# A change to a kernel

A Trainium2 kernel in raw Bass. Each change is traced through the code before it is run; then its result is given, and at the end why.

## The inputs

From the reference program:

~~~python
D_MODEL = 1024
BATCH = 1
SEQ = 256
DEPTH = 2
DEC_BATCH = 8
DEC_SEQ = 1
PAST_LEN = 2048
PAGE_SIZE = 128
MIX_WIDTH = D_MODEL
HG_WIDTH = 3 * D_MODEL // 8
HG_DK = 64
HG_DV = 64
HG_HEADS = HG_WIDTH // HG_DV
RET_WIDTH = 3 * D_MODEL // 8
RET_DV = 64
RET_HEADS = RET_WIDTH // RET_DV
RET_DK = RET_DV // 2
RET_QK = RET_HEADS * RET_DK
S5_WIDTH = MIX_WIDTH - HG_WIDTH - RET_WIDTH
S5_GROUP = 16
S5_GROUPS = S5_WIDTH // S5_GROUP
S5_STATE = 64
D_FF = 4 * D_MODEL
IN_WIDTH = 4 * HG_WIDTH + 2 * RET_QK + 2 * RET_WIDTH + S5_WIDTH
CHUNK = 16
ROPE_BASE = 10000.0
EPS = 1e-5
ALPHA = (2.0 * DEPTH) ** 0.25
BETA = (8.0 * DEPTH) ** -0.25
kernel_name = "hymba_hgrn2_retnet_s5_deepnorm_step"
~~~

The reference program's inputs, by name, type and shape:

~~~text
x_prompt: float32 [1, 256, 1024]
x_sample: float32 [8, 1, 1024]
state_hgrn: float32 [2, 8, 6, 64, 64]
state_ret: float32 [2, 8, 6, 32, 64]
state_s5_re: float32 [2, 8, 16, 64]
state_s5_im: float32 [2, 8, 16, 64]
w_in: float32 [2, 1024, 2944]
hgrn_lb_logits: float32 [2, 384]
hgrn_norm_w: float32 [2, 64]
ret_norm_w: float32 [2, 384]
s5_log_dt: float32 [2, 16]
s5_a_re: float32 [2, 16, 64]
s5_a_im: float32 [2, 16, 64]
s5_b_re: float32 [2, 16, 64, 16]
s5_b_im: float32 [2, 16, 64, 16]
s5_c_re: float32 [2, 16, 16, 64]
s5_c_im: float32 [2, 16, 16, 64]
s5_d: float32 [2, 256]
s5_glu_w: float32 [2, 256, 256]
s5_glu_b: float32 [2, 256]
w_out: float32 [2, 1024, 1024]
ln1_w: float32 [2, 1024]
ln1_b: float32 [2, 1024]
w_up: float32 [2, 1024, 4096]
w_down: float32 [2, 4096, 1024]
ln2_w: float32 [2, 1024]
ln2_b: float32 [2, 1024]
~~~

## The kernel

This version passes the check below. Parts that the changes do not touch are left out, as marked.

~~~python
from contextlib import ExitStack
import numpy as np
import concourse.bass as bass
from concourse import mybir
ALU = mybir.AluOpType
ACT = mybir.ActivationFunctionType
F32 = mybir.dt.float32
F32R = mybir.dt.float32r
U8 = mybir.dt.uint8
DEPTH = 2
D_MODEL = 1024
SEQ = 256
NSAMP = 8
PAST_LEN = 2048
T = SEQ + NSAMP
KT = D_MODEL // 128
HEADS = 6
DV = 64
HG_FT = HEADS * DV // 128
# ... lines 20 to 36 left out
DOWN_B = UP_B + FF_TILES // 2
N_CHUNKS = DOWN_B + 2 * KT
# ... lines 39 to 52 left out
N_TILES = tile_index(N_CHUNKS - 1) + 1
# ... lines 54 to 66 left out
N_CV = _at
MATS = 512 + 512 + 512 + 512
PLAN = [{c: [] for c in range(N_CHUNKS)} for _ in range(DEPTH)]
def _plan(step, *names, layers=range(DEPTH)):
    for layer in layers:
        PLAN[layer][step] += names
S5_FROM = (11, 2)
LATER = (2, 0)
TABLES_AT = UP_B + 11
PIECES = (2, 3, 3, 2, 2, 2, 2, 2, 2)
TABLE_STEPS = len(PIECES)
FIRST_UNITS = 10
ROT_AT = 4
_plan(10, *[("s5_tab_in", 0, _t) for _t in range(4)], layers=(0,))
_plan(11, *[("s5_tab_near", 0, _h) for _h in range(2)], layers=(0,))
for _l in range(DEPTH):
    _plan(S5_FROM[_l], ("s5_sel",), layers=(_l,))
    _plan(S5_FROM[_l] + 1, ("s5_in", 0), layers=(_l,))
    _plan(S5_FROM[_l] + 2, ("s5_in", 1), layers=(_l,))
# ... lines 86 to 95 stand in the diff
    _plan((18, 10)[_l], ("glu", 0), ("glu", 1), layers=(_l,))
    _plan(15 + _s, ("hg_far", 0), ("hg_far", 1), layers=(_l,))
    _plan(16, ("tr_rk", 0), ("tr_rk", 1), ("ret_score", 0), ("ret_score", 1), layers=(_l,))
    _plan(16 + _s, ("tr_hkd", 0), ("tr_hkd", 1), layers=(_l,))
    _plan(17, ("ret_score", 2), ("ret_score", 3), layers=(_l,))
    _plan(18, ("tr_rv_sample",), ("tr_rk_sample",), ("tr_rv", 0), ("tr_rv", 1), ("ret_score", 4), ("ret_score", 5), layers=(_l,))
    _plan(17 + _s, ("hg_o_sample",), ("hg_o", 0), ("hg_o", 1), ("hg_o", 2), ("hg_state",), layers=(_l,))
    _plan(19 + _s, ("hg_ms",), layers=(_l,))
    if _l:
        _plan(21, ("hg_rs", 0), ("hg_rs", 1), ("hg_rs", 2), layers=(_l,))
_plan(20, ("ret_kv", 0), ("ret_kv", 1), ("ret_o", 0), ("ret_o", 1), ("ret_o", 2), ("ret_state",))
_plan(21, ("ret_o_sample",))
_plan(22, ("ret_mu", 0), ("ret_mu", 1), ("ret_mu", 2))
_plan(22, ("hg_rs", 0), ("hg_rs", 1), ("hg_rs", 2), layers=(0,))
_plan(OUT0, ("ret_var",), ("ret_rs", 0), ("ret_rs", 1), ("ret_rs", 2))
for _k in range(KT - 2):
    _plan(OUT0 + _k + 2, ("ln_mu_part", 0, _k))
    _plan(DOWN_B + 2 * _k + 3, ("ln_mu_part", 1, _k))
_plan(UP_A - 1, ("ln1_mu",), ("ln1_var",))
for _l in range(DEPTH - 1):
# ... lines 116 to 122 stand in the diff
for _at in UNIT_ORDER:
    if _at[1][0] not in BY_ROW_TILE:
        UNITS_DONE[_at] = len(UNITS_DONE) + 1
MIX_BANKS = 4
BLOCK = 32
PACKED_LEVELS = 5
def build(nc, xT, weights, vectors, matrices, constants, level_masks, state_hg, state_rt, state_s5,
          y_out, hg_p_out, rt_p_out, s5_p_out, hg_s_out, rt_s_out, s5_s_out):
    with ExitStack() as ctx:
        def sb(name, shape, dt=F32):
            return ctx.enter_context(nc.sbuf_tensor(name, shape, dt))
        def sem(name):
            return ctx.enter_context(nc.semaphore(name))
# ... lines 136 to 147 left out
        masks = sb("masks", [128, PACKED_LEVELS, BLOCK], U8)
# ... lines 149 to 160 left out
        near_packed = sb("near_packed", [128, 2, 2 * HG_FT, BLOCK])
        V_tok = sb("V_tok", [128, 2, 2, 384])
        head_sd = sb("head_sd", [128, 2, 3, HEADS])
        with ExitStack() as mixers:
            def msb(name, shape, dt=F32):
                return mixers.enter_context(nc.sbuf_tensor(name, shape, dt))
            scratch = msb("scratch", [128, 8448])
            Kg = msb("Kg", [128, HG_FT, T])
            Qg = msb("Qg", [128, HG_FT, T])
# ... lines 170 to 174 left out
            late = msb("late", [128, 5760])
        with ExitStack() as mlp:
            def fsb(name, shape, dt=F32):
                return mlp.enter_context(nc.sbuf_tensor(name, shape, dt))
            h_high = fsb("h_high", [128, FF_HALF, T], F32R)
            h_low = fsb("h_low", [128, FF_HALF, T], F32R)
            relu = fsb("relu", [128, 2, T])
            h_full = fsb("h_full", [128, 2, T])
        def flat(a, b):
            return scratch[:, a:b]
# ... lines 185 to 191 stand in the diff
        P1, P2, P3 = flat(0, 512), flat(512, 1024), flat(1024, 1536)
        U_step = flat(1536, 2048).rearrange("p (q s k) -> p q s k", q=4, s=2)
        s5_end = flat(2048, 3072).rearrange("p (r j k) -> p r j k", r=2, j=S5_TILES)
        s5tmp = flat(0, 256).rearrange("p (i r j t) -> p i r j t", i=2, r=2, j=S5_TILES)
        U_wide = flat(8192, 8256).rearrange("p (h q t) -> p h q t", h=2, q=4)
# ... lines 197 to 201 left out
        kdec = [flat(3840 + 1536 * i, 4608 + 1536 * i).rearrange("p (a b) -> p a b", a=3) for i in range(2)]
# ... lines 203 to 244 left out
        unit_done = sem("unit_done")
        unit_free = [sem(f"unit_free{i}") for i in range(MIX_BANKS)]
        level_done = [sem(f"level_done{h}") for h in range(2)]
        far_done = [sem(f"far_done{h}") for h in range(2)]
        score_done = [sem(f"score_done{h}") for h in range(2)]
        y5_done, y5_free = sem("y5_done"), sem("y5_free")
# ... lines 251 to 285 left out
        first_ready = sem("first_ready")
# ... lines 287 to 292 left out
        s5end_ready = sem("s5end_ready")
        xss_ready = sem("xss_ready")
        q_ready = sem("q_ready")
        dec_ready = sem("dec_ready")
# ... lines 297 to 310 left out
        lnc_ready = sem("lnc_ready")
        lns_ready = sem("lns_ready")
        ln_ready = sem("ln_ready")
        hfull_ready = sem("hfull_ready")
        h_ready = sem("h_ready")
# ... lines 316 to 322 stand in the diff
            return UNIT_AT[l, name]
        def wait_unit(eng, l, name):
            if name[0] == "hg_level":
                r, h = name[1:]
                eng.wait_ge(level_done[h], 7 * l + r + 1)
            elif name[0] == "hg_far":
                eng.wait_ge(far_done[name[1]], l + 1)
            elif name[0] == "ret_score":
                eng.wait_ge(score_done[name[1] % 2], 3 * l + name[1] // 2 + 1)
            else:
                eng.wait_ge(unit_done, UNITS_DONE[l, name])
        def bank(l, name):
            return mix_bank[unit_index(l, name) % MIX_BANKS]
        def unit_freed(l, name):
            return unit_free[unit_index(l, name) % MIX_BANKS]
        def need(eng, s, n):
            if n > 0:
                eng.wait_ge(s, n)
        def wait_low(eng, n):
            eng.wait_ge(low_ready, n + 1)
        def dense_tile(eng, l, c):
            eng.wait_ge(chunk_done, l * N_CHUNKS + c + 1)
            g = l * N_TILES + tile_index(c)
            return stream_bank[g % STREAM_BANKS][:, 0:T], tile_free[g % STREAM_BANKS]
        block = ctx.enter_context(nc.Block())
        @block.sync
        def _(sp):
            sp.dma_start(vecs[:, :, :], vectors).then_inc(vecs_loaded, 16)
            for n in range(DEPTH * N_CHUNKS):
# ... lines 352 to 355 left out
                sp.dma_start(w_raw[:, n % RAW_SLOTS, :], weights[n // N_CHUNKS, n % N_CHUNKS]).then_inc(raw_loaded[n % RAW_SLOTS], 16)
# ... lines 357 to 359 left out
        @block.gpsimd
        def _(pool):
            def load_states(l):
                pool.dma_start(S_hg[:, :, :, :], state_hg[l]).then_inc(states_loaded, 16)
                pool.dma_start(S_rt[:, :, :, :], state_rt[l]).then_inc(states_loaded, 16)
            def own_block(l, i):
                pool.wait_ge(vs_ready, 2 * l + i // 3 + 1)
                if i == 0:
                    pool.wait_ge(y5_done, l + 1)
# ... lines 369 to 379 stand in the diff
            pool.dma_start(consts[:, a:a + n], constants[:, a:a + n]).then_inc(steps_loaded, 16)
            pool.memset(s5_near[:, :, :], 0.0).then_inc(cleared, 1)
            pool.memset(near_packed[:, :, :, :], 0.0).then_inc(cleared, 1)
            pool.memset(near[:, :, :, :, :], 0.0).then_inc(cleared, 1)
            pool.memset(st_p[:, :, :], 0.0).then_inc(cleared, 1)
# ... lines 385 to 391 left out
            for l in range(DEPTH):
# ... lines 393 to 395 left out
                else:
                    pool.wait_ge(chunk_done, l * N_CHUNKS)
                    pool.memset(level_space, 0.0).then_inc(cleared, 1)
                for k in range(N_IN):
                    if k > 2:
                        pool.wait_ge(chunk_done, l * N_CHUNKS + k - 2)
# ... lines 402 to 430 left out
        @block.tensor
        def _(pe):
            def unit(l, name):
                g = unit_index(l, name)
                need(pe, unit_free[g % MIX_BANKS], g // MIX_BANKS)
                return mix_bank[g % MIX_BANKS]
            def s5_tab_in(l, u):
# ... lines 438 to 440 left out
                b = unit(l, u)
# ... lines 442 to 444 left out
                mm.then_inc(unit_done, 1)
            def s5_tab_near(l, u):
                lx, h = u[1:]
                pe.wait_ge(pow_ready, 2 * lx + 1)
                b = unit(l, u)
                for jj in range(4):
                    j = 4 * h + jj
                    for r in range(2):
                        for i in range(S5_STEP):
                            o = b[32 * i:32 * i + 32, 128 * jj + 32 * i:128 * jj + 128]
                            mm = pe.matmul(o, BT_s5[:, r, j, :], tab_out[:, r, j, 0:S5_STEP - i, :].rearrange("p d c -> p (d c)"),
                                           start=(r == 0), stop=(r == 1), tile_position=(0, 32 * i))
                mm.then_inc(unit_done, 1)
            def s5_sel(l, u):
                pe.wait_ge(u_ready, 2 * l + 2)
                b = unit(l, u)
                for q in range(4):
                    for i in range(S5_STEP):
                        mm = pe.matmul(b[32 * i:32 * i + 32, 128 * q:128 * q + 128].rearrange("p (s k) -> p s k", s=2), ident[:, 32 * q:32 * q + 32],
                                       U[:, :, i:SEQ:S5_STEP], start=True, stop=True, tile_position=(0, 32 * i))
                mm.then_inc(unit_done, 1)
            def s5_in(l, u):
# ... lines 467 to 470 left out
                b = unit(l, u)
# ... lines 472 to 475 left out
                mm.then_inc(unit_done, 1)
            def s5_in_sample(l, u):
                pe.wait_ge(mats_loaded, 16 * (l + 1))
                pe.wait_ge(uwide_ready, l + 1)
                b = unit(l, u)
                for r in range(2):
                    for h in range(2):
                        at = 64 * r + 32 * h
# ... lines 484 to 492 stand in the diff
                            pe.matmul(o, s5_near[:, 4 * s + q, 32 * t:32 * t + 32], U_step[:, q, s, :], start=True, stop=False, tile_position=(0, 32 * q))
                        for r in range(2):
                            for q in range(4):
# ... lines 496 to 502 stand in the diff
                for j in range(8):
                    q = 32 * (j % 4)
                    o = b[q:q + 32, 8 * (j // 4):8 * (j // 4) + 8]
                    pe.matmul(o, C_s5[:, j, 0, :], s5xs[:, 0, j, :], start=True, stop=False, tile_position=(0, q))
                    mm = pe.matmul(o, Cs[:, j, :], s5xs[:, 1, j, :], start=False, stop=True, tile_position=(0, q))
                mm.then_inc(unit_done, 1)
            def transposes(l, u, src, rows, cols):
                b = unit(l, u)
                for i in range(src.shape[1]):
                    mm = pe.transpose(b[0:rows, 128 * i:128 * i + 128], src[:, i, cols], ident)
                mm.then_inc(unit_done, 1)
            def token_tile(t):
                return slice(128 * t, 128 * t + 128)
            sample = slice(SEQ, T)
# ... lines 517 to 526 left out
            def tr_hk_sample(l, u):
                pe.wait_ge(gate_ready, 9 * l + 9)
                transposes(l, u, Kg, NSAMP, sample)
            def tr_rk_sample(l, u):
                transposes(l, u, KR, NSAMP, sample)
            def tr_rk(l, u):
                pe.wait_ge(ret_ready, 2 * l + 2)
                transposes(l, u, KR, 128, token_tile(u[1]))
# ... lines 535 to 547 stand in the diff
                kd, qd = kdec[r % 2], qdec[r % 2]
                for f in range(3):
                    for t in range(2):
                        for i in range(4 if r < PACKED_LEVELS else 2 if r == 5 else 1):
                            to = BLOCK * i if r < PACKED_LEVELS else 64 * i
                            left = slice(128 * t + to, 128 * t + to + n)
# ... lines 554 to 568 stand in the diff
                if u[1]:
                    return
                pe.wait_ge(dec_ready, 9 * l + 8)
                banks = [unit(l, ("hg_far", h)) for h in range(2)]
                for f in range(3):
                    for h in range(2):
                        mm = pe.matmul(banks[h][:, 128 * f:128 * f + 128], kdec[1][64 * h:64 * h + 64, f, 0:128],
                                       qdec[1][64 * h:64 * h + 64, f, 128:256], start=True, stop=True, tile_position=(64 * h, 0))
                        if f == 2:
                            mm.then_inc(far_done[h], 1)
            def hg_state(l, u):
                pe.wait_ge(kt_ready, 2 * l + 2)
                b = unit(l, u)
                for ft in range(3):
                    for t in range(2):
                        for h in (2 * ft, 2 * ft + 1):
                            mm = pe.matmul(b[64 * (h % 2):64 * (h % 2) + 64, 64 * ft:64 * ft + 64], kt_hg[:, t, 64 * h:64 * h + 64],
                                           V_tok[:, t, 0, 64 * h:64 * h + 64], start=(t == 0), stop=(t == 1), tile_position=(0, 64 * (h % 2)))
                mm.then_inc(unit_done, 1)
            def hg_kv(l, u):
                ft = u[1]
                pe.wait_ge(ks_ready, 2 * l + 1)
                pe.wait_ge(vown_ready, 6 * l + ft + 1)
# ... lines 592 to 598 stand in the diff
                pe.wait_ge(ks_ready, 2 * l + 2)
                b = unit(l, u)
# ... lines 601 to 615 stand in the diff
                if ft == 0:
                    pe.wait_ge(near_top_ready, 10 * l + 10)
                    pe.wait_ge(far_ready, 2 * l + 2)
                    pe.wait_ge(vtok_ready, 4 * l + 2)
                b = unit(l, u)
                halves = [(h, b[64 * h:64 * h + 64, :], slice(128 * ft + 64 * h, 128 * ft + 64 * h + 64)) for h in range(2)]
                for h, o, hc in halves:
                    pe.matmul(o[:, 0:128], V_tok[:, 0, 0, hc], near[:, h, ft, 0, :], start=True, stop=True, tile_position=(0, 64 * h))
                for h, o, hc in halves:
                    pe.matmul(o[:, 128:256], V_tok[:, 0, 0, hc], far[:, h, ft, :], start=True, stop=False, tile_position=(0, 64 * h))
                for h, o, hc in halves:
                    mm = pe.matmul(o[:, 128:256], V_tok[:, 1, 0, hc], near[:, h, ft, 1, :], start=False, stop=True, tile_position=(0, 64 * h))
                mm.then_inc(unit_done, 1)
            def hg_o_sample(l, u):
                pe.wait_ge(qshg_ready, l + 1)
                b = unit(l, u)
# ... lines 632 to 635 left out
                mm.then_inc(unit_done, 1)
            def ret_o_sample(l, u):
                pe.wait_ge(qsrt_ready, l + 1)
                b = unit(l, u)
# ... lines 640 to 643 left out
                mm.then_inc(unit_done, 1)
            def ret_score(l, u):
# ... lines 646 to 648 left out
                pair = [(h, unit(l, ("ret_score", h))) for h in (u[1], u[1] + 1)]
                for h, b in pair:
                    q, i = 32 * (h % 4), h // 4
                    pe.matmul(b[:, 0:256], KR[q:q + 32, i, 0:128], QR[q:q + 32, i, 0:256], start=True, stop=True, tile_position=(q, 0))
                for h, b in pair:
                    q, i = 32 * (h % 4), h // 4
                    pe.matmul(b[:, 256:384], KR[q:q + 32, i, 128:256], QR[q:q + 32, i, 128:256], start=True, stop=True,
                              tile_position=(q, 0)).then_inc(score_done[h % 2], 1)
            def ret_state(l, u):
                pe.wait_ge(ktr_ready, 2 * l + 2)
                pe.wait_ge(vtok_ready, 4 * l + 4)
                b = unit(l, u)
                for heads in ((0, 1, 2, 3), (4, 5)):
                    for t in range(2):
                        for h in heads:
                            q, i = 32 * (h % 4), h // 4
                            mm = pe.matmul(b[q:q + 32, 64 * i:64 * i + 64], kt_rt[:, t, 32 * h:32 * h + 32], V_tok[:, t, 1, 64 * h:64 * h + 64],
                                           start=(t == 0), stop=(t == 1), tile_position=(0, q))
                mm.then_inc(unit_done, 1)
            def ret_o(l, u):
# ... lines 669 to 671 left out
                b = unit(l, u)
                halves = [(h, 64 * (h % 2), b[64 * (h % 2):64 * (h % 2) + 64, :], slice(64 * h, 64 * h + 64)) for h in (2 * ft, 2 * ft + 1)]
                for h, at, o, hc in halves:
                    pe.matmul(o[:, 0:128], V_tok[:, 0, 1, hc], RS[:, h, 0:128], start=True, stop=True, tile_position=(0, at))
                for h, at, o, hc in halves:
                    pe.matmul(o[:, 128:256], V_tok[:, 0, 1, hc], RS[:, h, 128:256], start=True, stop=False, tile_position=(0, at))
                for h, at, o, hc in halves:
                    mm = pe.matmul(o[:, 128:256], V_tok[:, 1, 1, hc], RS[:, h, 256:384], start=False, stop=True, tile_position=(0, at))
                mm.then_inc(unit_done, 1)
            def glu(l, u):
                pe.wait_ge(gelu_done, l + 1)
                b = unit(l, u)
                for k in range(2):
                    mm = pe.matmul(b[:, 0:T], glu_w[:, k, 128 * u[1]:128 * u[1] + 128], Y[:, k, :], start=(k == 0), stop=(k == 1))
                mm.then_inc(unit_done, 1)
            def head_mean(l, u, src):
                b = unit(l, u)
                pe.matmul(b[:, 0:T], cv("head_mean"), src, start=True, stop=True).then_inc(unit_done, 1)
            def head_power(l, u, w):
                b = unit(l, u)
# ... lines 692 to 694 left out
                mm.then_inc(unit_done, 1)
            def head_spread(l, u, w):
                b = unit(l, u)
                for t, n in enumerate((128, 128, NSAMP)):
                    for h in range(2):
                        one = 2 * u[1] + h
                        mm = pe.matmul(b[64 * h:64 * h + 64, 128 * t:128 * t + n], head_sd[0:n, w, t, one:one + 1].broadcast_to([n, 64]), ident[0:n, 0:n],
                                       start=True, stop=True, tile_position=(0, 64 * h))
                mm.then_inc(unit_done, 1)
# ... lines 704 to 718 left out
            def ln_mu_part(l, u):
                w, k = u[1:]
                b = unit(l, (f"ln{w + 1}_mu",)) if k == 0 else bank(l, (f"ln{w + 1}_mu",))
                pe.wait_ge(res_ready, 16 * l + 8 * w + k + 1)
                pe.matmul(b[:, 0:T], cv("model_mean"), (X1, X)[w][:, k, :], start=(k == 0), stop=False)
            def model_mean(l, u, w, ready, src):
                mean = ready is res_ready
                b = bank(l, u) if mean else unit(l, u)
                for k in range(KT - 2 if mean else 0, KT):
                    pe.wait_ge(ready, 16 * l + 8 * w + k + 1)
                    mm = pe.matmul(b[:, 0:T], cv("model_mean"), src[:, k, :], start=(k == 0), stop=(k == KT - 1))
                mm.then_inc(unit_done, 1)
            def ln1_mu(l, u):
                model_mean(l, u, 0, res_ready, X1)
            def ln1_var(l, u):
                model_mean(l, u, 0, lnsq_ready, sq)
            def ln2_mu(l, u):
                model_mean(l, u, 1, res_ready, X)
            def ln2_var(l, u):
# ... lines 738 to 744 stand in the diff
                n = l * N_CHUNKS + c
                g = l * N_TILES + tile_index(c)
                bnk = stream_bank[g % STREAM_BANKS]
                first = c < DOWN_A or (UP_B <= c < DOWN_B) or (c - DOWN_A) % 2 == 0
                last = c < DOWN_A or (UP_B <= c < DOWN_B) or (c - DOWN_A) % 2 == 1
                if kks[0] == 0:
                    if first:
                        need(pe, tile_free[g % STREAM_BANKS], g // STREAM_BANKS)
                    wait_low(pe, n)
                down = DOWN_A <= c < UP_B or c >= DOWN_B
                for kk in kks:
# ... lines 756 to 765 left out
                    blk = slice(128 * k % CHUNK, 128 * k % CHUNK + 128)
# ... lines 767 to 772 left out
            for l in range(DEPTH):
                for c in range(N_CHUNKS):
                    if c == OUT0:
                        dense(l, OUT0, range(0, 5))
                        dense(l, OUT0 + 1, range(0, 5))
                        for u in PLAN[l][c]:
# ... lines 779 to 786 left out
                    for u in PLAN[l][c]:
                        units[u[0]](l, u)
        @block.scalar
        def _(act):
            def tile(l, c):
                return dense_tile(act, l, c)
            def got(l, name):
                wait_unit(act, l, name)
                return bank(l, name), unit_freed(l, name)
            def copied(s, n, freed):
                act.wait_ge(s, n)
                act.sem_inc(freed, 1)
            def split_high(n):
                if n >= DEPTH * N_CHUNKS:
# ... lines 801 to 813 left out
            def table_copies(l, lx, part):
# ... lines 815 to 819 left out
                else:
                    for h in range(2):
                        b, fu = got(l, ("s5_tab_near", lx, h))
                        bv = b[:, :].rearrange("p (j n) -> p j n", j=4)
                        for i in range(S5_STEP):
                            rows = slice(32 * i, 32 * i + 32)
                            act.activation(s5_near[rows, 4 * h:4 * h + 4, 32 * i:128], bv[rows, :, 32 * i:128], ACT.Copy).then_inc(tab_ready, 1)
                        copied(tab_ready, 12 * lx + 4 * h + 8, fu)
            def near_top(l, r):
                n = 32 if r == 5 else 64
                for h in range(2):
                    b, fu = got(l, ("hg_level", r, h))
# ... lines 832 to 835 left out
            def near_unpack(l):
                act.wait_ge(near_ready, 10 * l + 10)
                for i in range(4):
                    rows = slice(BLOCK * i, BLOCK * i + BLOCK)
                    act.activation(near[rows, :, :, :, BLOCK * i:BLOCK * i + BLOCK],
                                   near_packed[rows, :, :, :].rearrange("p h (f t) c -> p h f t c", t=2), ACT.Copy).then_inc(near_top_ready, 1)
# ... lines 842 to 844 left out
            def mixer_work(l, c):
                if HF < c <= HF + 3:
# ... lines 847 to 855 left out
                    act.activation(Kg[:, i, :], sig_n[:, i, :], ACT.Copy, scale=one_lb).then_inc(gate_ready, 1)
                elif HQ < c <= HQ + 3:
                    i = c - 1 - HQ
                    p, fr = tile(l, HQ + i)
                    act.activation(Qg[:, i, :], p, ACT.Sigmoid).then_inc(qsig_ready, 1)
# ... lines 861 to 876 left out
                elif RV < c <= RV + 3:
                    i = c - 1 - RV
                    p, fr = tile(l, RV + i)
                    act.activation(Vf[:, 3 + i, :], p, ACT.Copy).then_inc(v_ready, 1)
                    copied(v_ready, 6 * l + 3 + i + 1, fr)
# ... lines 882 to 888 stand in the diff
                    f2 = Fg[:, :, :].rearrange("p f (n c) -> p f n c", c=2)
                    g2 = Gg[:, :, :].rearrange("p f (n c) -> p f n c", c=2)
                    d2 = kdec[0].rearrange("p f (n c) -> p f n c", c=2)
                    act.activation(d2[:, :, :, 1], k2[:, :, :, 1], ACT.Copy).then_inc(first_ready, 1)
                    act.activation(g2[:, :, :, 0], f2[:, :, :, 1], ACT.Copy).then_inc(first_ready, 1)
# ... lines 894 to 926 left out
                if c == 16 + s:
                    for h in range(2):
                        b, fu = got(l, ("hg_far", h))
                        act.activation(far[:, h, :, :], b[:, 0:384].rearrange("p (a b) -> p a b", a=3), ACT.Copy).then_inc(far_ready, 1)
                        copied(far_ready, 2 * l + h + 1, fu)
                if c == 17 + s:
                    for t in range(2):
                        b, fu = got(l, ("tr_hkd", t))
                        act.activation(kt_hg[:, t, :], b[:, 0:384], ACT.Copy).then_inc(kt_ready, 1)
                        copied(kt_ready, 2 * l + t + 1, fu)
                if c == 18 + s:
                    b, fu = got(l, ("hg_o_sample",))
# ... lines 939 to 944 left out
                    for ft in range(3):
                        b, fu = got(l, ("hg_o", ft))
# ... lines 947 to 949 left out
                    b, fu = got(l, ("hg_state",))
# ... lines 951 to 955 left out
                if c == 19:
# ... lines 957 to 960 left out
                    act.activation(kr_tok, b[0:NSAMP, 0:256], ACT.Copy).then_inc(ks_ready, 1)
# ... lines 962 to 977 left out
                if c == 22:
                    b, fu = got(l, ("ret_o_sample",))
                    pq = b[:, 0:32].rearrange("p (i b h) -> p i b h", i=2, b=4)
                    for hp in range(2):
                        for bb in range(2):
                            dst = MIX[64 * hp:64 * hp + 64, 3:6, SEQ:T].rearrange("p f (b c) -> p f b c", c=2)[:, :, :, bb]
                            src = pq[64 * bb:64 * bb + 64, :, :, :]
                            act.activation(dst[:, 0:2, :], src[:, 0, :, hp::2].rearrange("p b h -> p h b"), ACT.Copy).then_inc(ort_copied, 1)
                            act.activation(dst[:, 2, :], src[:, 1, :, hp], ACT.Copy).then_inc(ort_copied, 1)
# ... lines 987 to 999 left out
            def mixer_end(l):
                act.wait_ge(chunk_done, l * N_CHUNKS + N_IN)
# ... lines 1002 to 1048 left out
            for l in range(DEPTH):
                for c in range(N_CHUNKS):
                    split_high(l * N_CHUNKS + c + AHEAD)
# ... lines 1052 to 1073 left out
        @block.vector
        def _(dve):
            last = {"sem": None, "n": 0}
            count = {}
            def put(ins, s=None):
                s = dve_step if s is None else s
                count[s.name] = count.get(s.name, 0) + 1
                ins.then_inc(s, 1)
                last["sem"], last["n"] = s, count[s.name]
            def settle():
                dve.wait_ge(last["sem"], last["n"])
# ... lines 1085 to 1087 left out
            def free(s):
                settle()
                dve.sem_inc(s, 1)
            def got(l, name):
                wait_unit(dve, l, name)
                return bank(l, name), unit_freed(l, name)
# ... lines 1094 to 1099 left out
            def split_low(n):
                if n >= DEPTH * N_CHUNKS:
# ... lines 1102 to 1104 left out
            def split_a(l, part, k, src, m):
                dve.wait_ge(ahigh_ready, 24 * l + 8 * part + k + 1)
                put(tt(a_low[:, m, :], src[:, m, :], a_high[:, m, :].bitcast(F32), ALU.subtract), a_ready)
            def s5_tables(l):
# ... lines 1109 to 1114 left out
                t0, t1, th = par[:, 14:16, :], par[:, 16:18, :], row(TH).unsqueeze(1).broadcast_to(pair)
# ... lines 1116 to 1157 left out
                of_turn = far_turn.unsqueeze(1).broadcast_to([128, 2, n])
                settle()
                chain(tt(far_turn.rearrange("p (j k) -> p j k", j=S5_TILES), row(TH).unsqueeze(2).broadcast_to([128, S5_TILES, S5_CHUNKS]),
                         cv("steps").unsqueeze(1).broadcast_to([128, S5_TILES, S5_CHUNKS]), ALU.mult))
# ... lines 1162 to 1176 left out
                put(cp(mag_step[:, :, :], row(T1).unsqueeze(2).broadcast_to([128, S5_TILES, S5_CHUNKS])))
# ... lines 1178 to 1181 left out
                def wide(i, shape):
                    return row(i).unsqueeze(1).unsqueeze(3).broadcast_to(shape)
# ... lines 1184 to 1186 left out
                gr = row(GR).unsqueeze(2).broadcast_to(one)
                gi = row(GI).unsqueeze(2).broadcast_to(one)
# ... lines 1189 to 1197 left out
                for d in range(S5_STEP):
                    src, dst = tab_out[:, :, :, d, :], tab_out[:, :, :, d + 1, :]
                    put(tt(t0, src, wide(ABR, both), ALU.mult))
                    chain(tt(t1, src, wide(ABI, both), ALU.mult))
# ... lines 1202 to 1207 left out
                for i in range(S5_STEP - 1, 0, -1):
                    src, dst = s5_pow_in[l][:, :, :, i, :], s5_pow_in[l][:, :, :, i - 1, :]
                    put(tt(t0, src, wide(ABR, both), ALU.mult))
                    chain(tt(t1, src, wide(ABI, both), ALU.mult))
# ... lines 1212 to 1214 left out
                    if i == 1:
                        dve.sem_inc(table_ready, 1)
# ... lines 1217 to 1220 left out
            def s5_half(l, h):
                b, fu = got(l, ("s5_in", h))
                bb = b[:, :].rearrange("p (r j k) -> p r j k", r=2, j=4)
                js = slice(4 * h, 4 * h + 4)
                shape = [128, 2, 4, S5_CHUNKS]
                c = rot[:, 0, js, :].unsqueeze(1).broadcast_to(shape)
                s = rot[:, 1, js, :].unsqueeze(1).broadcast_to(shape)
# ... lines 1228 to 1234 left out
                for r in range(2):
                    at = slice(256 * r, 256 * r + 256)
                    put(dve.tensor_tensor_scan(P2[:, at], mag_step[:, js, :].rearrange("p j k -> p (j k)"), P1[:, at], 0.0, ALU.mult, ALU.add))
                settle()
                put(tt(p1, p2, c, ALU.mult))
                chain(tt(p3, p2, s, ALU.mult))
                put(tt(s5_end[:, 0, js, :], p1[:, 0, :, :], p3[:, 1, :, :], ALU.subtract))
                put(tt(s5_end[:, 1, js, :], p1[:, 1, :, :], p3[:, 0, :, :], ALU.add), s5end_ready)
# ... lines 1243 to 1249 stand in the diff
                shape = [128, 2, 4, NSAMP]
                put(tt(U_wide[:, :, :, :], U[:, :, SEQ:T].unsqueeze(2).broadcast_to(shape), cv("quad_sum").unsqueeze(1).unsqueeze(3).broadcast_to(shape), ALU.mult), uwide_ready)
            def s5_states(l):
                settle()
                if l:
# ... lines 1255 to 1265 left out
                def wide(i):
                    return row(i).unsqueeze(1).unsqueeze(3).broadcast_to([128, 2, S5_TILES, NSAMP])
# ... lines 1268 to 1277 left out
                dve.sem_inc(fu, 1)
                dve.sem_inc(xss_ready, 1)
            def s5_gelu_argument(l):
                dve.wait_ge(y5_done, l + 1)
# ... lines 1282 to 1285 left out
                free(y5_free)
# ... lines 1287 to 1295 left out
            def level_decay(l, r):
                half = 1 << r
                k_l, k_r = halves(Kg[:, :, 0:256], half)
                q_l, q_r = halves(Qg[:, :, 0:256], half)
                F_l, F_r = halves(Fg[:, :, :], half)
                G_l, G_r = halves(Gg[:, :, :], half)
                if r >= 2:
                    for h in range(2):
                        wait_unit(dve, l, ("hg_level", r - 2, h))
                if r == 0:
                    dve.wait_ge(gate_ready, 9 * l + 9)
                settle()
                if r == 0:
                    put(tt(halves(kdec[0], 1)[0], k_l, F_r, ALU.mult), dec_ready)
                    put(dve.memset(G_r, 1.0))
                    dve.wait_ge(first_ready, 2 * l + 2)
                    chain(tt(F_r, F_r, F_l, ALU.mult))
                    return
                put(tt(halves(qdec[r % 2], half)[1], q_r, F_r, ALU.mult))
                put(tt(halves(kdec[r % 2], half)[0], k_l, G_l, ALU.mult), dec_ready)
                nb = 3 * SEQ // (2 * half)
                F2 = Fg[:, :, :].rearrange("p f (n c) -> p (f n) c", c=2 * half)
                G2 = Gg[:, :, :].rearrange("p f (n c) -> p (f n) c", c=2 * half)
                settle()
                chain(tt(G2[:, :, 0:half], G2[:, :, 0:half], F2[:, :, 2 * half - 1:2 * half].broadcast_to([128, nb, half]), ALU.mult))
                if r < 7:
                    put(tt(F2[:, :, half:2 * half], F2[:, :, half:2 * half], F2[:, :, half - 1:half].broadcast_to([128, nb, half]), ALU.mult))
            def near_level(l, r):
                m = masks[:, r, :].unsqueeze(1).broadcast_to([128, 2 * HG_FT, BLOCK])
                if r == 0:
                    need(dve, near_top_ready, 10 * l)
                for h in range(2):
                    b, fu = got(l, ("hg_level", r, h))
                    put(dve.copy_predicated(near_packed[:, h, :, :], m, b[:, 0:2 * HG_FT * BLOCK].rearrange("p (a c) -> p a c", a=2 * HG_FT)), near_ready)
                free(got(l, ("hg_level", r, 0))[1])
                dve.sem_inc(fu, 1)
            def rotary(l, X_):
# ... lines 1333 to 1335 left out
                put(tt(X_[:, :, :], X_[:, :, :], cv("cos").unsqueeze(1).broadcast_to([128, 2, T]), ALU.mult))
                chain(tt(sw, sw, cv("sin").unsqueeze(1).broadcast_to([128, 2, T]), ALU.mult))
# ... lines 1338 to 1344 left out
            def hgrn_sample_decay(l):
                dve.wait_ge(states_loaded, 32 * (l + 1))
                S = S_hg[:, :, :, :].rearrange("p a b v -> p (a b) v")
                put(tt(S, S, Fs[:, :, :].rearrange("p a b -> p (a b)").unsqueeze(2).broadcast_to([128, 24, DV]), ALU.mult))
            def hgrn_sample_add(l, ft):
                b, fu = got(l, ("hg_kv", ft))
# ... lines 1351 to 1354 left out
            def hgrn_sample_q(l):
                settle()
                for ft in range(3):
                    put(tt(qs_hg[:, ft, :, :], S_hg[:, ft, :, :], Qg[:, ft, SEQ:T].unsqueeze(2).broadcast_to([128, NSAMP, DV]), ALU.mult),
                        qshg_ready if ft == 2 else None)
            def ret_sample_add(l, i):
                b, fu = got(l, ("ret_kv", i))
# ... lines 1362 to 1365 left out
            def ret_sample_q(l):
                settle()
                for i in range(2):
                    put(tt(qs_rt[:, i, :, :], S_rt[:, i, :, :], QR[:, i, SEQ:T].unsqueeze(2).broadcast_to([128, NSAMP, DV]), ALU.mult),
# ... lines 1370 to 1389 left out
            def mixer_work(l, c):
                if c in (S5_FROM[l] + 2, S5_FROM[l] + 3):
                    s5_half(l, c - S5_FROM[l] - 2)
                s = LATER[l]
                if 6 <= c < 9:
                    hgrn_q(l, c - 6)
                if c == (15, 6)[l]:
                    s5_states(l)
                if c == (16, 8)[l]:
                    s5_gelu_argument(l)
                if 9 + s <= c < 14 + s:
                    near_level(l, c - 9 - s)
                if 14 + s <= c < (17 + s, 16)[l]:
# ... lines 1403 to 1411 stand in the diff
                if c == (17, 9)[l]:
                    dve.wait_ge(gel_ready, 3 * l + 1)
                    put(tt(Y, Y, gel, ALU.mult), gelu_done)
                if c == 15 + s:
                    for h in range(2):
                        wait_unit(dve, l, ("hg_level", 6, h))
                    settle()
                    put(tt(kdec[0], Kg[:, :, 0:256], Gg, ALU.mult), dec_ready)
# ... lines 1420 to 1531 left out
            for l in range(DEPTH):
                for c in range(N_CHUNKS):
                    split_low(l * N_CHUNKS + c + AHEAD)
# ... lines 1535 to 1570 left out
                    elif c > DOWN_B:
                        if (c - DOWN_B) % 2 == 0:
                            residual(l, 1, (c - DOWN_B) // 2 - 1)
                        if c == N_CHUNKS - 1:
# ... lines 1575 to 1593 left out
def _constants():
    c = np.zeros((128, N_CV), np.float32)
    def put(name, value):
        a, n = CV[name]
        c[:, a:a + n] = value
# ... lines 1599 to 1603 left out
    pos = np.concatenate([np.arange(SEQ), np.full(NSAMP, PAST_LEN)]).astype(np.float32)
    ang = (inv[:, None] * pos[None, :]).astype(np.float32).astype(np.float64)
# ... lines 1606 to 1612 left out
    left = 255 - np.arange(256)
    kd = np.zeros((2, 128, 256))
    kd[:, :, :192] = np.exp(left[:, None] * np.repeat(log_gamma, RET_DK)[None, :]).reshape(2, 128, 192)
    put("k_decay", kd.transpose(1, 0, 2).reshape(128, 512))
# ... lines 1617 to 1624 left out
    masks = np.zeros((128, PACKED_LEVELS, BLOCK), np.uint8)
    s, t = np.arange(128)[:, None] % BLOCK, np.arange(BLOCK)[None, :]
# ... lines 1627 to 1640 left out
    def put(name, value):
        at, n = PV[name]
        vec[:, :, at:at + n] = value
# ... lines 1644 to 1694 left out
~~~

## The check

Each version is built for the chip and then run in the instruction-level simulator with its race detector on. The run must end, and the outputs must be finite and agree with the reference within bounds. A version can fail by a data race, a semaphore race, a deadlock, NaN or inf, wrong values, a read of memory that it has not written, or a refusal by the build. The simulator fills memory that was never written with NaN and refuses most reads of bytes that still belong to an earlier tile.

## Change 1, to the kernel above

~~~diff
--- before.py
+++ after.py
@@ -86,10 +86,13 @@
     _plan((14, 5)[_l], ("s5_in_sample",), layers=(_l,))
 for _l in range(DEPTH):
     _s = LATER[_l]
-    for _r in range(7):
+    _plan(7 + _s, ("hg_first", 0), ("hg_first", 1), layers=(_l,))
+    _plan(8 + _s, ("hg_first", 2), layers=(_l,))
+    for _r in range(1, 7):
         _plan(8 + _s + _r, *[("hg_level", _r, _h) for _h in range(2)], layers=(_l,))
     _plan(11, ("tr_hi", 0), ("tr_hi", 1), ("tr_hi_sample",), ("tr_hk_sample",), layers=(_l,))
-    _plan((15, 6)[_l], ("s5_out",), layers=(_l,))
+    _plan((15, 6)[_l], ("s5_out", 0), layers=(_l,))
+    _plan((16, 7)[_l], ("s5_out", 1), layers=(_l,))
     _plan((15, 7)[_l], ("s5_out_sample",), layers=(_l,))
     for _f in range(3):
         _plan(13 + _s + _f, ("hg_kv", _f), layers=(_l,))
@@ -116,7 +119,8 @@
     _plan(TABLES_AT, *[("s5_tab_in", _l + 1, _t) for _t in range(4)], layers=(_l,))
     _plan(TABLES_AT + 1, *[("s5_tab_near", _l + 1, _h) for _h in range(2)], layers=(_l,))
 _plan(N_CHUNKS - 1, ("ln2_mu",), ("ln2_var",))
-UNIT_ORDER = [(_l, u) for _l in range(DEPTH) for c in range(N_CHUNKS) for u in PLAN[_l][c] if u[0] not in ("s5_out", "ln_mu_part")]
+UNITS_OF = {"s5_out": lambda u: [], "ln_mu_part": lambda u: [], "hg_first": lambda u: [("hg_level", 0, h) for h in range(2)] if u[1] == 0 else []}
+UNIT_ORDER = [(_l, u) for _l in range(DEPTH) for c in range(N_CHUNKS) for u in PLAN[_l][c] for u in UNITS_OF.get(u[0], lambda u: [u])(u)]
 UNIT_AT = {u: n for n, u in enumerate(UNIT_ORDER)}
 BY_ROW_TILE = ("hg_level", "hg_far", "ret_score")
 UNITS_DONE = {}
@@ -185,7 +189,8 @@
         tab_in = late[:, 0:2048].rearrange("p (j r n) -> p j r n", j=S5_TILES, r=2)
         tab_out = late[:, 2048:4608].rearrange("p (r j d c) -> p r j d c", r=2, j=S5_TILES, d=S5_STEP + 1)
         gates = late[:, 0:1584].rearrange("p (a b) -> p a b", a=6)
-        v_own = late[0:NSAMP, 1584:3632].rearrange("p (i a b) -> p i a b", i=2, a=NSAMP)
+        v_own = [x.rearrange("p (a b) -> p a b", a=NSAMP) for x in (late[0:NSAMP, 1584:2608], late[0:NSAMP, 2608:3632], scratch[0:NSAMP, 3584:4608])]
+        V_OWN = (0, 1, 0, 1, 0, 2)
         vs_tok = late[0:NSAMP, 4608:5376].rearrange("p (a b) -> p a b", a=2)
         ks_tok = late[0:NSAMP, 5376:5760]
         kr_tok = late[0:NSAMP, 3632:3888]
@@ -316,7 +321,6 @@
         a_ready = sem("a_ready")
         s5fin_ready = sem("s5fin_ready")
         cleared = sem("cleared")
-        vown_read = sem("vown_read")
         outs = {n: sem("stored_" + n) for n in ("y", "hg_p", "rt_p", "s5_p", "hg_s", "rt_s", "s5_s")}
         MIX_ORDER = (0, 1, 2, 6, 7, 3, 4, 5)
         def unit_index(l, name):
@@ -369,11 +373,11 @@
                 if 2 <= i <= 4:
                     wait_unit(pool, l, ("hg_kv", i - 2))
                 elif i == 5:
-                    pool.wait_ge(vown_read, 2 * l + 1)
+                    wait_unit(pool, l, ("tr_hkd", 1))
                 elif l:
                     wait_unit(pool, l - 1, ("ret_kv", 1))
                 src = vs_tok[:, i // 3, 128 * (i % 3):128 * (i % 3) + 128]
-                pool.affine_select(out=v_own[:, i % 2, :, :], in_=src.unsqueeze(1).broadcast_to([NSAMP, NSAMP, 128]),
+                pool.affine_select(out=v_own[V_OWN[i]], in_=src.unsqueeze(1).broadcast_to([NSAMP, NSAMP, 128]),
                                    compare_op=ALU.is_equal, fill=0.0, base=0, pattern=[[-1, NSAMP], [0, 128]],
                                    channel_multiplier=1).then_inc(vown_ready, 1)
             a, n = CV["steps"]
@@ -484,9 +488,10 @@
                         mm = pe.matmul(b[:, at:at + 32], B_s5[:, h, r, :], U_wide[:, h, :, :].rearrange("p q t -> p (q t)"), start=True, stop=True)
                 mm.then_inc(unit_done, 1)
             def s5_out(l, u):
-                need(pe, y5_free, l)
-                pe.wait_ge(s5end_ready, 2 * l + 2)
-                for s in range(2):
+                if u[1] == 0:
+                    need(pe, y5_free, l)
+                    pe.wait_ge(s5end_ready, 2 * l + 2)
+                for s in (u[1],):
                     for t in range(S5_STEP):
                         for q in range(4):
                             o = y5_bank[32 * q:32 * q + 32, s, 64 * t:64 * t + 64]
@@ -496,7 +501,8 @@
                                 o = y5_bank[32 * q:32 * q + 32, s, 64 * t + 1:64 * t + 64]
                                 mm = pe.matmul(o, tab_out[:, r, 4 * s + q, t + 1, :], s5_end[:, r, 4 * s + q, 0:63], start=False, stop=(r == 1),
                                                tile_position=(0, 32 * q))
-                mm.then_inc(y5_done, 1)
+                if u[1]:
+                    mm.then_inc(y5_done, 1)
             def s5_out_sample(l, u):
                 pe.wait_ge(xss_ready, l + 1)
                 b = unit(l, u)
@@ -535,13 +541,31 @@
             def tr_hkd(l, u):
                 pe.wait_ge(dec_ready, 9 * l + 9)
                 transposes(l, u, kdec[0], 128, token_tile(u[1]))
+            def hg_first(l, u):
+                f = u[1]
+                if f == 0:
+                    for h in range(2):
+                        unit(l, ("hg_level", 0, h))
+                    pe.wait_ge(first_ready, 2 * l + 1)
+                    pe.wait_ge(dec_ready, 9 * l + 1)
+                pe.wait_ge(q_ready, 3 * l + f + 1)
+                banks = [bank(l, ("hg_level", 0, h)) for h in range(2)]
+                for t in range(2):
+                    for i in range(4):
+                        block = slice(128 * t + BLOCK * i, 128 * t + BLOCK * i + BLOCK)
+                        for h in range(2):
+                            rows = slice(64 * h, 64 * h + 64)
+                            pos = (64 * h, BLOCK * i)
+                            o = banks[h][BLOCK * i:BLOCK * i + BLOCK, BLOCK * (2 * f + t):BLOCK * (2 * f + t) + BLOCK].rearrange("p (n c) -> p n c", c=2)
+                            qv = Qg[rows, f, block].rearrange("p (n c) -> p n c", c=2)
+                            pe.matmul(o[:, :, 0], Kg[rows, f, block], qv[:, :, 0], start=True, stop=True, tile_position=pos)
+                            mm = pe.matmul(o[:, :, 1], kdec[0][rows, f, block], qv[:, :, 1], start=True, stop=True, tile_position=pos)
+                            if f == 2 and t == 1 and i == 3:
+                                mm.then_inc(level_done[h], 1)
             def hg_level(l, u):
                 r, part = u[1:]
                 if part:
                     return
-                if r == 0:
-                    pe.wait_ge(first_ready, 2 * l + 1)
-                    pe.wait_ge(q_ready, l + 1)
                 pe.wait_ge(dec_ready, 9 * l + r + 1)
                 banks = [unit(l, ("hg_level", r, h)) for h in range(2)]
                 n = BLOCK if r < 6 else 64
@@ -554,15 +578,8 @@
                             right = left if r < PACKED_LEVELS else slice(128 * t + to + n, 128 * t + to + 2 * n)
                             for h in range(2):
                                 rows = slice(64 * h, 64 * h + 64)
-                                pos = (64 * h, to)
-                                o = banks[h][to:to + n, n * (2 * f + t):n * (2 * f + t) + n]
-                                if r == 0:
-                                    ov = o.rearrange("p (n c) -> p n c", c=2)
-                                    qv = Qg[rows, f, right].rearrange("p (n c) -> p n c", c=2)
-                                    pe.matmul(ov[:, :, 0], Kg[rows, f, left], qv[:, :, 0], start=True, stop=True, tile_position=pos)
-                                    mm = pe.matmul(ov[:, :, 1], kd[rows, f, left], qv[:, :, 1], start=True, stop=True, tile_position=pos)
-                                else:
-                                    mm = pe.matmul(o, kd[rows, f, left], qd[rows, f, right], start=True, stop=True, tile_position=pos)
+                                mm = pe.matmul(banks[h][to:to + n, n * (2 * f + t):n * (2 * f + t) + n], kd[rows, f, left], qd[rows, f, right],
+                                               start=True, stop=True, tile_position=(64 * h, to))
                                 if f == 2 and t == 1 and right.stop == SEQ:
                                     mm.then_inc(level_done[h], 1)
             def hg_far(l, u):
@@ -592,7 +609,7 @@
                 b = unit(l, u)
                 for h in range(2):
                     mm = pe.matmul(b[64 * h:64 * h + 64, :].rearrange("p (b v) -> p b v", b=8), ks_tok[:, 128 * ft + 64 * h:128 * ft + 64 * h + 64],
-                                   v_own[:, ft % 2, :, 64 * h:64 * h + 64], start=True, stop=True, tile_position=(0, 64 * h))
+                                   v_own[V_OWN[ft]][:, :, 64 * h:64 * h + 64], start=True, stop=True, tile_position=(0, 64 * h))
                 mm.then_inc(unit_done, 1)
             def ret_kv(l, u):
                 i = u[1]
@@ -601,15 +618,9 @@
                 for h in range(4 * i, min(4 * i + 4, HEADS)):
                     pe.wait_ge(vown_ready, 6 * l + 3 + h // 2 + 1)
                     o = b[32 * (h % 4):32 * (h % 4) + 32, :].rearrange("p (b v) -> p b v", b=8)
-                    mm = pe.matmul(o, kr_tok[:, 32 * h:32 * h + 32], v_own[:, (3 + h // 2) % 2, :, 64 * (h % 2):64 * (h % 2) + 64],
+                    mm = pe.matmul(o, kr_tok[:, 32 * h:32 * h + 32], v_own[V_OWN[3 + h // 2]][:, :, 64 * (h % 2):64 * (h % 2) + 64],
                                    start=True, stop=True, tile_position=(0, 32 * (h % 4)))
-                    if h == 1:
-                        mm.then_inc(vown_read, 1)
-                    if h == 3:
-                        mm.then_inc(vown_read, 1)
-                        pe.wait_ge(vown_read, 2 * l + 2)
-                        pe.sem_inc(unit_done, 1)
-                    if h == 5:
+                    if h in (3, 5):
                         mm.then_inc(unit_done, 1)
             def hg_o(l, u):
                 ft = u[1]
@@ -738,7 +749,7 @@
                 model_mean(l, u, 1, lnsq_ready, sq)
             units = dict(s5_tab_in=s5_tab_in, s5_tab_near=s5_tab_near, s5_sel=s5_sel, s5_in=s5_in, s5_in_sample=s5_in_sample, s5_out=s5_out, s5_out_sample=s5_out_sample, tr_hi=tr_hi, tr_hi_sample=tr_hi_sample,
                          tr_rv=tr_rv, tr_rv_sample=tr_rv_sample, tr_hk_sample=tr_hk_sample, tr_rk_sample=tr_rk_sample, tr_rk=tr_rk, tr_hkd=tr_hkd,
-                         hg_level=hg_level, hg_far=hg_far, hg_state=hg_state, hg_kv=hg_kv, ret_kv=ret_kv, hg_o=hg_o, hg_o_sample=hg_o_sample,
+                         hg_first=hg_first, hg_level=hg_level, hg_far=hg_far, hg_state=hg_state, hg_kv=hg_kv, ret_kv=ret_kv, hg_o=hg_o, hg_o_sample=hg_o_sample,
                          ret_o_sample=ret_o_sample, ret_score=ret_score, ret_state=ret_state, ret_o=ret_o, glu=glu, hg_ms=hg_ms, ret_mu=ret_mu,
                          ret_var=ret_var, hg_rs=hg_rs, ret_rs=ret_rs, ln_mu_part=ln_mu_part, ln1_mu=ln1_mu, ln1_var=ln1_var, ln2_mu=ln2_mu, ln2_var=ln2_var)
             def dense(l, c, kks):
@@ -882,7 +893,7 @@
                 elif HGT < c <= HGT + 5:
                     gate_sigmoid(l, c - 1 - HGT)
                 s = LATER[l]
-                if c == 7 + s:
+                if c == 6 + s:
                     act.wait_ge(gate_ready, 9 * l + 9)
                     act.wait_ge(cleared, 5 + l)
                     k2 = Kg[:, :, 0:256].rearrange("p f (n c) -> p f n c", c=2)
@@ -1243,7 +1254,7 @@
             def hgrn_q(l, j):
                 dve.wait_ge(qsig_ready, 3 * l + j + 1)
                 p, fr = tile(l, HQ + j)
-                put(tt(Qg[:, j, :], Qg[:, j, :], p, ALU.mult), None if j < 2 else q_ready)
+                put(tt(Qg[:, j, :], Qg[:, j, :], p, ALU.mult), q_ready)
                 free(fr)
             def s5_sample_inputs(l):
                 dve.wait_ge(u_ready, 2 * l + 2)
@@ -1403,9 +1414,10 @@
                     hgrn_sample_add(l, c - 14 - s)
                 if c == (12, 4)[l]:
                     s5_sample_inputs(l)
-                if c == 7 + s:
+                if c == 6 + s:
                     dve.wait_ge(cleared, 5 + l)
-                if 7 + s <= c < 15 + s:
+                    level_decay(l, 0)
+                if 8 + s <= c < 15 + s:
                     level_decay(l, c - 7 - s)
                 if c == 12:
                     hgrn_sample_decay(l)
~~~

### Trace

1. Hunks in order.
- PLAN: level 0 becomes three `hg_first` entries, two at step 7+s and one at 8+s. `s5_out` splits into part 0 at (15, 6) and part 1 at (16, 7).
- UNIT_ORDER: `UNITS_OF` gives `hg_first` 0 the two units `("hg_level", 0, h)`, and nothing for parts 1 and 2.
- Buffers: `v_own` becomes a list of three, the third in `scratch[0:8, 3584:4608]`. `V_OWN` maps six blocks to them.
- Semaphores: `vown_read` goes.
- Pool: block 5 waits for `("tr_hkd", 1)`.
- PE `s5_out`: one s per call, with `y5_done` incremented on part 1.
- PE `hg_first`: new, writing the two level-0 banks and incrementing `level_done[h]` at f == 2.
- PE `hg_level`: the r == 0 branch goes.
- PE `hg_kv` and `ret_kv`: new operands, and `unit_done` directly at h 3 and 5.
- `units` gains `hg_first`.
- ACT: level-0 preparation moves from 7+s to 6+s.
- DVE: `hgrn_q` increments `q_ready` at every j. `level_decay(l, 0)` moves to 6+s, and the rest start at 8+s.

2. Plan order for layer 0, s = LATER[0] = 2. `_plan` appends, so textual order is list order. Step 9 holds `("hg_first", 0), ("hg_first", 1)`. Step 10 already holds four `("s5_tab_in", 0, t)`, put there by the line before the loops. `_plan(8 + _s, ("hg_first", 2), ...)` appends behind them. Step 11 starts with `s5_tab_near`, then `s5_sel`, then `("hg_level", 1, h)` as its level entry.

3. Unit numbers. The printed plan lines put nothing of layer 0 before step 9. So `("hg_level", 0, 0)` is g = 0 and `("hg_level", 0, 1)` is g = 1. The `s5_tab_in` units t = 0..3 are g = 2, 3, 4, 5, in banks 2, 3, 0, 1. `hg_first` 2 adds no unit.

4. Does the third table unit find its bank free? `unit` runs `need(pe, unit_free[g % MIX_BANKS], g // MIX_BANKS)`. For g = 4 this is `unit_free[0]` at 1. The use of bank 0 to be freed is g = 0, the level-0 score of half 0. Its consumer is DVE `near_level(0, 0)`, which does `free(got(l, ("hg_level", r, 0))[1])` at c = 9 + s = 11. Before that, `wait_unit` waits for `level_done[0]` at 7·0 + 0 + 1 = 1.

5. Who gives `level_done[0]` its first increment? In `hg_first` it is `if f == 2 and t == 1 and i == 3: mm.then_inc(level_done[h], 1)`. Parts 0 and 1 give none. Part 2 stands after all four `s5_tab_in` in step 10, and PE runs `for u in PLAN[l][c]: units[u[0]](l, u)` in order. PE stops in `s5_tab_in` t = 2 at `unit_free[0]` ≥ 1. DVE waits for `level_done[0]` ≥ 1, which PE would post only two entries later. This is a cycle: PE → `unit_free[0]` → DVE → `level_done[0]` → PE.

6. Could something else free bank 0? Units 2 and 3 use other banks, so `table_copies` for them raises `unit_free[2]` and `unit_free[3]`. The body of `s5_tab_in` is partly left out, but its `b = unit(l, u)` is printed. In the old plan, level 0 was at 8 + 2 + 0 = 10, after the tables. There the tables were g = 0..3 and level 0 was g = 4, 5, waiting only for table copies, so no such ring existed. The cycle is new.

7. The `s5_out` split is traced next. In PSUM each (s, t) group finishes before the next `start=True` in its quadrants. The split adds no open group across the gap, and `y5_bank` is separate from the mix banks. Readers wait for `y5_done`, now at part 1. In layer 0, part 1 is at step 16. `("hg_kv", 0)` is at 13 + 2 + 0 = 15 and waits `vown_ready` ≥ 1. That comes from pool `own_block(0, 0)`, which does `pool.wait_ge(y5_done, l + 1)`. `y5_done` reaches 1 only at step 16, behind the blocked `hg_kv`. This is a second cycle, PE → pool → PE. The former plan had the whole `s5_out` in step 15, listed before `hg_kv` 0. In layer 1, part 1 is at 7 and `hg_kv` 0 at 13, so no cycle arises there.

8. Is `q_ready` consistent? It rises three times per layer. `hg_first` waits `3 * l + f + 1`: 1, 2, 3 in layer 0 and 4, 5, 6 in layer 1. `level_decay` for r > 0 relies on DVE's own settle after the Q products. The count closes. For other readers of `q_ready` in left-out lines nothing can be said.

9. The `hg_first` operands. `Kg` rows are ready behind `first_ready`, since ACT waits `gate_ready` 9l + 9 before it. `kdec[0]` odd columns come from ACT's first `first_ready`, and even ones from DVE's first `dec_ready`. Both are waited at f == 0. Output columns 32·(2f + t) reach 192, inside the bank. Row tiles at 64h write separate banks, as the Trainium skill's PSUM page asks of different row tiles. `("hg_level", 0, h)` remains in `UNIT_AT`, so `bank` resolves.

10. The `v_own` slots. Block 2 reuses slot 0 after `hg_kv` 0. Block 3 reuses slot 1 after `hg_kv` 1. Block 4 reuses slot 0 after `hg_kv` 2. Block 5 takes slot 2. That slot covers `kdec[0]`, at 3840:4608, whose last printed reader is `tr_hkd` 1, and the new wait names it. What occupies 3584:3840 is in left-out lines. `ret_kv` 0 reads slots 1 and 0, and `ret_kv` 1 reads slot 2. Layer 1's block 0 waits for `ret_kv` 1 of layer 0. With h 3 and 5 each closing its call, `unit_done` rises once per call, so the removed `vown_read` leaves no printed wait behind.

11. Is the moved DVE work in time? `level_decay(0, 0)` at c = 8 follows `hgrn_q` j = 2 in the same call and waits `cleared` 5, and ACT's counterpart also moves to 8. `hg_first` 0 at PE step 9 can therefore issue. PE reaches step 10, so nothing printed diverts it from the wait in step 4.

12. Weighing. The first failure is the cycle at layer 0, step 10, certain on every schedule because it rests on program order and counts. The cycle at step 15 would follow if the first were absent. No printed line shows a race or a bad operand met before step 10; left-out scratch views leave a small doubt. The forecast is a hang, with PE at `unit_free[0]`, DVE at `level_done[0]`, and the other engines behind them.

Verdict before the run: it deadlocks (chance of passing: 2 in 100).

### Result

The version deadlocked.

~~~text
DeadlockException: Deadlock detected!
simulate(): machine quiescent with 43 timeline(s) still parked — deadlock:
  core 0 I-469: parked on SemWait { wait: SyncWait { sync_type: semaphore, id: 115, ant_name: Some("chunk_done"), wait_mode: sem_ge_imm, wait_value: Some(12), wait_reg: None }, receive_overhead_ns: 8 }
  core 0 I-7712: parked on SemWait { wait: SyncWait { sync_type: semaphore, id: 119, ant_name: Some("unit_done"), wait_mode: sem_ge_imm, wait_value: Some(3), wait_reg: None }, receive_overhead_ns: 8 }
  core 0 I-86: parked on SemWait { wait: SyncWait { sync_type: semaphore, id: 112, ant_name: Some("low_ready"), wait_mode: sem_ge_imm, wait_value: Some(15), wait_reg: None }, receive_overhead_ns: 0 }
  core 0 I-942: parked on SemWait { wait: SyncWait { sync_type: semaphore, id: 120, ant_name: Some("unit_free0"), wait_mode: sem_ge_imm, wait_value: Some(1), wait_reg: None }, receive_overhead_ns: 29 }
[cut]
~~~

## Trying a fix

Steps 4 and 5 found it: `unit_free0` at 1 parks the g = 4 table unit, and `unit_done` at 3 awaits that same unit. `hg_first` 2 must precede the tables. Step 7's cycle needs `s5_out` 1 before `hg_kv` 0; moving both parts earlier keeps the split.

~~~diff
--- before.py
+++ after.py
@@ -88,10 +88,10 @@
     _s = LATER[_l]
     _plan(7 + _s, ("hg_first", 0), ("hg_first", 1), layers=(_l,))
-    _plan(8 + _s, ("hg_first", 2), layers=(_l,))
+    _plan((9, 8)[_l], ("hg_first", 2), layers=(_l,))
     for _r in range(1, 7):
         _plan(8 + _s + _r, *[("hg_level", _r, _h) for _h in range(2)], layers=(_l,))
     _plan(11, ("tr_hi", 0), ("tr_hi", 1), ("tr_hi_sample",), ("tr_hk_sample",), layers=(_l,))
-    _plan((15, 6)[_l], ("s5_out", 0), layers=(_l,))
-    _plan((16, 7)[_l], ("s5_out", 1), layers=(_l,))
+    _plan((14, 6)[_l], ("s5_out", 0), layers=(_l,))
+    _plan((15, 7)[_l], ("s5_out", 1), layers=(_l,))
     _plan((15, 7)[_l], ("s5_out_sample",), layers=(_l,))
     for _f in range(3):
~~~

In layer 0 `level_done` now rises in step 9, so `near_level(0, 0)` can free both banks for table units 2 and 3. `s5_out` 1 in step 15 precedes `hg_kv` 0, and `s5_out` 0 in step 14 needs only `s5_half` 1 of DVE step 14. Bank numbers stay as they were. What remains is a hidden race: the earlier level-0 preparation and the third `v_own` slot use scratch whose other views are left out. A pass is more likely than not. Chance of passing: 77 in 100.

The patched version passed the check.

The run confirms the two moves together, neither of them alone; the patched version was not run on a chip. The patch cures the fault and keeps the `s5_out` split, but all three `hg_first` parts now share step 9 in layer 0. "must precede the tables" is too strong: preceding the third table unit suffices, so a place between the second and the third in step 10 would also serve by the counts, though it was not run. "needs only `s5_half` 1" describes the printed wait, not the data: part 0 reads the first half's `s5_end`, and part 1, which has no wait of its own, relies on that wait for the second half. "What remains is a hidden race" named only a risk: the race detector found none.

## Why change 1 failed

The rule comes from the code: PE issues units in plan order, and `unit` waits until the bank's earlier use is freed. A unit whose finishing part stands behind a later user of its bank can never be freed. Before the change one `hg_level` call took both level-0 banks and posted both signals, behind the tables, so nothing stood between. A chip would hang too, since the ring needs only program order and counts.

The trace in hindsight. The forecast was right. Steps 3 to 5 decided it and hold. Step 12 places DVE at `level_done[0]`, which the cut message does not show. Steps 6, 8 and 10 each name left-out lines: the body of `s5_tab_in`, other readers of `q_ready`, and the scratch at 3584:3840. Step 7's second cycle was not reached in the run. The patched version lacks it: `("s5_out", 1)` stands in step 15, appended before `hg_kv` 0. Its pass also shows the three-slot `v_own` and the `q_ready` counts acceptable to the checker.

To carry over. When a unit that holds ring banks is split over several plan steps, number the units issued between its first part and the part that signals completion. If one of them wraps onto a held bank, its wait can never be met; the list order inside a shared step decides.
